# A change to a kernel

A Trainium2 kernel in Tile for eight cores. Each change is traced through the code before it is run; then its result is given, and at the end why.

## The inputs

From the reference program:

~~~python
D_MODEL = 2048
BATCH = 1
SEQ = 256
DEPTH = 1
CHUNK = 64
N_LEFT_CHUNKS = 8
BAND = (N_LEFT_CHUNKS + 1) * CHUNK
ATT_WIDTH = D_MODEL // 2
ATT_HEADS = 8
ATT_HEAD_DIM = ATT_WIDTH // ATT_HEADS
MAX_REL = 128
REL_SIZE = 2 * MAX_REL + 1
GRN_WIDTH = D_MODEL - ATT_WIDTH
GRN_HEADS = 8
GRN_KEY_DIM = GRN_WIDTH // GRN_HEADS
GRN_VAL_DIM = GRN_WIDTH // GRN_HEADS
MIX_WIDTH = ATT_WIDTH + GRN_WIDTH
IN_COLS = 3 * ATT_WIDTH + 4 * GRN_WIDTH
D_FF = -(-8 * D_MODEL // (3 * 256)) * 256
EPS = 1e-6
kernel_name = "hybrid_chunk_attn_hgrn2_block"
_drawn_inputs = setup_float32
def setup_float32(seed: int = 0) -> dict:
    key = jax.random.key(0)
    ks = jax.random.split(key, 16)
    f32 = jnp.float32
    x = jax.random.normal(ks[0], (BATCH, SEQ, D_MODEL), f32)
    norm1_gain = 1.0 + 0.02 * jax.random.normal(ks[1], (DEPTH, D_MODEL), f32)
    w_in = jax.random.normal(ks[2], (DEPTH, D_MODEL, IN_COLS), f32) * D_MODEL ** -0.5
    rel_bias = 0.1 * jax.random.normal(ks[3], (DEPTH, ATT_HEADS, REL_SIZE), f32)
    lower_bounds = 0.1 * jax.random.normal(ks[4], (DEPTH + 1, GRN_WIDTH), f32)
    grn_norm_gain = 1.0 + 0.02 * jax.random.normal(ks[5], (DEPTH, GRN_VAL_DIM), f32)
    attn_out_gain = 1.0 + 0.02 * jax.random.normal(ks[6], (DEPTH, ATT_WIDTH), f32)
    w_out = jax.random.normal(ks[7], (DEPTH, MIX_WIDTH, D_MODEL), f32) * MIX_WIDTH ** -0.5
    norm2_gain = 1.0 + 0.02 * jax.random.normal(ks[8], (DEPTH, D_MODEL), f32)
    w_gate = jax.random.normal(ks[9], (DEPTH, D_MODEL, D_FF), f32) * D_MODEL ** -0.5
    w_up = jax.random.normal(ks[10], (DEPTH, D_MODEL, D_FF), f32) * D_MODEL ** -0.5
    w_down = jax.random.normal(ks[11], (DEPTH, D_FF, D_MODEL), f32) * D_FF ** -0.5
    final_gain = 1.0 + 0.02 * jax.random.normal(ks[12], (D_MODEL,), f32)
    return {"x": x, "norm1_gain": norm1_gain, "w_in": w_in, "rel_bias": rel_bias,
            "lower_bounds": lower_bounds, "grn_norm_gain": grn_norm_gain,
            "attn_out_gain": attn_out_gain, "w_out": w_out, "norm2_gain": norm2_gain,
            "w_gate": w_gate, "w_up": w_up, "w_down": w_down, "final_gain": final_gain}
def setup_float32(seed=0):
    import zlib
    import numpy as np
    out = dict(_drawn_inputs(seed))
    spreads = {}
    factors = {'lower_bounds': 8.0,
     'grn_norm_gain': 6.814,
     'attn_out_gain': 4.566,
     'norm2_gain': 4.718,
     'final_gain': 2.903}
    for name, (base, spread) in spreads.items():
        noise = np.random.default_rng([zlib.crc32(name.encode()), seed]).standard_normal(out[name].shape)
        drawn = base * np.exp(spread * noise) if base else spread * noise
        out[name] = __import__('jax').numpy.asarray(drawn.astype(out[name].dtype))
    for name, factor in factors.items():
        out[name] = (out[name] * factor).astype(out[name].dtype)
    return out
def setup_inputs():
    return {k: jnp.asarray(v).astype(jnp.bfloat16) for k, v in setup_float32(0).items()}
~~~

## The kernel

This version passes the check below.

~~~python
import concourse.bass as bass
from concourse import mybir
BF = mybir.dt.bfloat16
F32 = mybir.dt.float32
U8 = mybir.dt.uint8
ACT = mybir.ActivationFunctionType
ALU = mybir.AluOpType
AXX = mybir.AxisListType.X
EPS = 1e-6
G8 = [list(range(8))]
A8 = ("core_a", "core_b", "hbm")
SCALE = 128 ** -0.5
SYNC = mybir.DependencyInfo(mybir.DependencyClass.Sync, mybir.DependencyReason.DATA)
def input_shard_spec():
    return {
        "rel_bias": (None, A8, None),
        "lower_bounds": (None, A8),
        "attn_out_gain": (None, A8),
        "w_out": (None, None, A8),
        "norm2_gain": (None, A8),
        "w_gate": (None, None, A8),
        "w_up": (None, None, A8),
        "w_down": (None, None, A8),
        "final_gain": (A8,),
    }
def kernel(tc, ins, outs):
    nc = tc.nc
    with tc.sbuf_pool(name="sb", bufs=1) as sb:
        with tc.manual_schedule():
            _body(tc, nc, ins, outs, sb)
def _body(tc, nc, ins, outs, sb):
    early = tc.psum_pool(name="ps", bufs=8)
    pp = early.__enter__()
    def bank(dt=F32):
        return pp.tile([128, 512 if dt == F32 else 1024], dt, name="bank", tag="bank")
    def T(name, shape, dt=BF, tag=None):
        return sb.tile(shape, dt, name=name, **({"tag": tag} if tag else {}))
    V, A, P, PE, SP = nc.vector, nc.scalar, nc.gpsimd, nc.tensor, nc.sync
    wm = T("wm", [128, 512])
    V.memset(wm[:].bitcast(F32), 0.0)
    def warm(n):
        wb = bank()
        for _ in range(n):
            PE.matmul(wb[:], lhsT=wm[:, 0:128], rhs=wm[:], start=True, stop=True)
    warm(8)
    inflight = []
    def load(out, in_, depth=4, after=(), eng=SP):
        i_ = eng.dma_start(out=out, in_=in_).ins
        deps = [d for d in after]
        if depth and len(inflight) >= depth:
            deps.append(inflight[-depth])
        for d in deps:
            tc.add_manual_dep(i_, d.name, SYNC, reason="load pacing")
        inflight.append(i_)
        return i_
    x = ins["x"][0]
    xs = T("xs", [128, 2, 2048])
    xsf = xs[:].rearrange("p h c -> p (h c)")
    xv = x.rearrange("(h p) c -> p h c", p=128)
    for c in range(4):
        load(xs[:, :, c * 512:(c + 1) * 512], xv[:, :, c * 512:(c + 1) * 512], depth=0)
    pid = SP.partition_id()
    par = pid % 2
    pr = pid // 2
    wv = ins["w_in"][0].rearrange("(k p) c -> p k c", p=128)
    winb = T("winb", [128, 3, 16, 256])
    win = [winb[:, r] for r in range(3)]
    wg_own = T("wgown", [128, 16, 128])
    tbase = [4096 - par * 1024, par * 1024, 5120 - par * 3072]
    qoff = [((pr + 3 - r) % 4) * 256 for r in range(3)]
    col = [SP.snap(tbase[r] + qoff[r]) for r in range(3)]
    gcol = SP.snap(pid * 128 + 6144)
    owncol = SP.snap(pid * 256)
    def load_win(r, k0, k1, **kw):
        load(win[r][:, k0:k1, :], wv[:, k0:k1, bass.ds(col[r], 256)], **kw)
    A.preload_act_table_set("natural_log_exp_and_others")
    g1r = T("g1r", [16, 128])
    A.dma_start(out=g1r[:], in_=ins["norm1_gain"][0].rearrange("(k p) -> k p", p=128))
    apid = A.partition_id()
    acol = A.snap((4096 - (apid % 2) * 1024) + ((apid // 2 + 3) % 4) * 256)
    for c in range(4):
        load(win[0][:, 4 * c:4 * c + 4, :], wv[:, 4 * c:4 * c + 4, bass.ds(acol, 256)], depth=0, eng=A)
    identf = T("identf", [128, 128], F32)
    P.memset(identf[:], 0.0)
    P.affine_select(out=identf[:], in_=identf[:], compare_op=ALU.not_equal, fill=1.0, base=0,
                    pattern=[[-1, 128]], channel_multiplier=1)
    ident = T("ident", [128, 128])
    V.tensor_copy(ident[:], identf[:])
    rext = nc.dram_tensor("rext", [512], BF)
    rb = ins["rel_bias"][0]
    P.dma_start(out=rext[0:257].rearrange("(o c) -> o c", o=1), in_=rb[0:1, 0:257])
    P.dma_start(out=rext[257:512].rearrange("(c o) -> c o", o=1), in_=rb[0:1, 256:257].broadcast_to([255, 1]))
    lbr = T("lbr", [128, 2])
    P.dma_start(out=lbr[:], in_=ins["lower_bounds"].rearrange("r p -> p r"))
    gn = T("gn", [128, 1])
    P.dma_start(out=gn[:], in_=ins["grn_norm_gain"].rearrange("o p -> p o"))
    ag = T("ag", [128, 1])
    P.dma_start(out=ag[:], in_=ins["attn_out_gain"].rearrange("o p -> p o"))
    g2 = T("g2", [128, 2])
    P.dma_start(out=g2[:], in_=ins["norm2_gain"][0].rearrange("(b p) -> p b", p=128))
    fg = T("fg", [128, 256])
    P.dma_start(out=fg[:], in_=ins["final_gain"][:].rearrange("(o c) -> o c", o=1).broadcast_to([128, 256]))
    anti = T("anti", [128, 128])
    P.memset(anti[:], 0.0)
    P.affine_select(out=anti[:], in_=anti[:], compare_op=ALU.not_equal, fill=128 ** 0.5, base=-127,
                    pattern=[[1, 128]], channel_multiplier=1)
    cmf = T("cmf", [128, 128], F32)
    P.memset(cmf[:], 1.0)
    P.affine_select(out=cmf[:], in_=cmf[:], compare_op=ALU.is_ge, fill=0.0, base=0,
                    pattern=[[1, 128]], channel_multiplier=-1)
    ones = T("ones", [128, 128])
    V.memset(ones[:], 1.0)
    ones8 = T("ones8", [8, 128], F32)
    V.memset(ones8[:], 1.0)
    epsb = T("epsb", [128, 1], F32)
    V.memset(epsb[:], EPS)
    g1p = bank(BF)
    PE.transpose(g1p[:, 0:16], g1r[:], ident[0:16, 0:16])
    g1 = T("g1", [128, 16], F32)
    V.tensor_copy(g1[:], g1p[:, 0:16])
    sndb = T("sndb", [128, 3, 8, 256])
    rcvb = T("rcvb", [128, 3072], F32)
    snd = [sndb[:, r] for r in range(3)]
    rcv = [rcvb[:, 1024 * r:1024 * r + 1024].bitcast(BF).rearrange("p (s t) -> p s t", s=8) for r in range(3)]
    for r in range(3):
        P.memset(snd[r].rearrange("p s t -> p (s t)").bitcast(F32), 0.0)
    hk = T("hk", [128, 2, 128])
    for b in range(2):
        src = rext[1 + 128 * b:1 + 128 * b + 128]
        P.dma_start(out=hk[:, b, :], in_=bass.AP(tensor=src.tensor, offset=src.offset, ap=[[1, 128], [1, 128]]))
    def rsqrt_mean(out, in_, n, tmp):
        p = out.shape[0]
        A.activation(tmp, in_, ACT.Ln, bias=epsb[0:p, :], scale=1.0 / n)
        A.activation(out, tmp, ACT.Exp, scale=-0.5)
    vpid = V.partition_id()
    vpr = vpid // 2
    vq = [V.snap(((vpr + 3 - r) % 4) * 2) for r in range(3)]
    vp = [V.snap(((vpr + r + 1) % 4) * 2) for r in range(3)]
    xt = T("xt", [128, 16, 256])
    xo = T("xo", [128, 2, 2, 128], F32)
    junk = xo[:, 0].rearrange("p b t -> p (b t)").bitcast(BF)
    loc = [None] + [T(f"loc{r}", [128, 2, 256]) for r in (1, 2)]
    mx = [T(f"mx{h}", [128, 2, 128]) for h in range(2)]
    mall = [T(f"mall{h}", [128, 8, 2, 128]) for h in range(2)]
    sa = [T(f"sa{h}", [1, 128], F32) for h in range(2)]
    saall = [T(f"saall{h}", [8, 128], F32) for h in range(2)]
    x2g = [T(f"x2g{h}", [128, 2, 128]) for h in range(2)]
    h2b = T("h2b", [128, 2, 8, 2, 128])
    h2 = [h2b[:, h] for h in range(2)]
    sx = [T(f"sx{h}", [1, 128], F32) for h in range(2)]
    sxall = [T(f"sxall{h}", [8, 128], F32) for h in range(2)]
    sndf = sndb[:].rearrange("p r s t -> p (r s t)")
    ff = [sndf[:, 768 * h:768 * h + 768].rearrange("p (n t) -> p n t", n=6) for h in range(2)]
    gsb, slb, usb = [sndf[:, 1536 * i:1536 * i + 1536].bitcast(F32).rearrange("p (n t) -> p n t", n=6)
                     for i in (1, 2, 3)]
    fall = [T(f"fall{h}", [128, 8, 5, 128]) for h in range(2)]
    fall5 = [mall[0][0:64, 4 * h:4 * h + 4].rearrange("p r s t -> p (r s t)").rearrange("p (r t) -> p r t", r=8)
             for h in range(2)]
    fin = [T(f"fin{h}", [128, 129], F32) for h in range(2)]
    finall = [rcvb[:, 1032 * h:1032 * h + 1032].rearrange("p (r c) -> p r c", r=8) for h in range(2)]
    wo = T("wo", [128, 16, 256])
    wov = ins["w_out"][0].rearrange("(k p) c -> p k c", p=128)
    wgu = T("wgu", [128, 16, 2, 704])
    gv = ins["w_gate"][0].rearrange("(k p) c -> p k c", p=128)
    uv = ins["w_up"][0].rearrange("(k p) c -> p k c", p=128)
    wl = xsf[:, 0:2048].rearrange("p (k c) -> p k c", k=16)
    wd = winb[:].rearrange("p r k c -> p (r k c)").rearrange("p (r b c) -> p r b c", r=8, b=6)
    dv = ins["w_down"][0].rearrange("(r q) c -> r q c", q=704)
    def load_gu(c0, c1, **kw):
        for c in range(c0, c1):
            load(wgu[:, 2 * c:2 * c + 2, 0, :], gv[:, 2 * c:2 * c + 2, :], **kw)
            load(wgu[:, 2 * c:2 * c + 2, 1, :], uv[:, 2 * c:2 * c + 2, :])
    shared = [t[:] for t in [rcvb] + mall + saall + [h2b] + sxall + fall]
    with tc.collective(replica_groups=G8, shared_outs=shared, sems=17) as cc:
        sems = list(cc.sems)
        def send(dst, src, pattern="R p f -> S p R f", a2a=False):
            s = sems.pop(0)
            kw = {"rearrange": pattern} if a2a else {"repeat": pattern}
            inc = cc.remote_dma_broadcast_einops(dst, src, remote_sem=s, **kw)
            return (s, inc, dst)
        def recv(tok):
            cc.wait_inc(tok[0], tok[1], acquire=[tok[2]])
        ss1 = T("ss1", [128, 2, 4], F32)
        pj = [None] * 3
        def proj(r, k0, k1):
            if k0 == 0:
                pj[r] = bank()
            for k in range(k0, k1):
                for b in range(2):
                    PE.matmul(pj[r][:, b * 256:(b + 1) * 256], lhsT=win[r][:, k, b * 128:(b + 1) * 128],
                              rhs=xt[:, k, :], start=(k == 0 and b == 0), stop=(k == 15), skip_group_check=True)
        for c in range(4):
            pt = bank(BF)
            ptv = pt[:].rearrange("p (k h t) -> p k h t", k=4, h=2)
            for k in range(4):
                for h in range(2):
                    cc_ = (4 * c + k) * 128
                    PE.transpose(ptv[:, k, h, :], xs[:, h, cc_:cc_ + 128], ident[:])
            V.tensor_tensor(xt[:, 4 * c:4 * c + 4, :], pt[:].rearrange("p (k t) -> p k t", k=4),
                            g1[:, 4 * c:4 * c + 4].unsqueeze(2).broadcast_to([128, 4, 256]), op=ALU.mult)
            for h in range(2):
                A.activation(junk, xs[:, h, c * 512:(c + 1) * 512], ACT.Square, accum_out=ss1[:, h, c:c + 1])
        proj(0, 0, 16)
        s1 = T("s1", [128, 2], F32)
        V.tensor_reduce(s1[:], ss1[:], axis=AXX, op=ALU.add)
        rs1 = T("rs1", [128, 2], F32)
        s1t = T("s1t", [128, 2], F32)
        rsqrt_mean(rs1[:], s1[:], 2048, s1t[:])
        rbp = bank()
        for h in range(2):
            PE.matmul(rbp[:, h * 128:(h + 1) * 128], lhsT=rs1[:, h:h + 1].broadcast_to([128, 128]),
                      rhs=identf[:], start=True, stop=True)
        rbc = T("rbc", [128, 256], F32)
        A.copy(rbc[:], rbp[:, 0:256])
        def evac(r):
            return V.tensor_tensor(snd[r][:, bass.ds(vq[r], 2), :], pj[r][:].rearrange("p (b t) -> p b t", b=2),
                                   rbc[:].unsqueeze(1).broadcast_to([128, 2, 256]), op=ALU.mult)
        for c in range(3):
            load_win(1, 4 * c, 4 * c + 4)
        e0 = evac(0)
        load_win(1, 12, 16, after=[e0.ins])
        for c in range(3):
            load_win(2, 4 * c, 4 * c + 4)
        a0 = send(rcv[0], snd[0], "R p S f -> S p R f", a2a=True)
        mq = T("mq", [1, 128])
        V.memset(mq[:], 0.0)
        V.memset(mq[:, 0:64], 1.0)
        mk = T("mk", [1, 128])
        V.memset(mk[:], 0.0)
        V.memset(mk[:, 64:128], -1e30)
        cm = T("cm", [128, 128], U8)
        V.tensor_copy(cm[:], cmf[:])
        V.memset(cm[0:64, 64:128], 0)
        cmask = T("cmask", [128, 256], F32)
        V.memset(cmask[:], 1.0)
        for c in range(4):
            V.memset(cmask[:, 64 * c:64 * c + 1], 0.0)
        at = T("at", [128, 2, 128])
        V.memset(at[:], 0.0)
        lbe = T("lbe", [128, 4], F32)
        V.tensor_tensor(lbe[:, 0:1], lbr[:, 1:2], lbr[:, 0:1], op=ALU.subtract)
        A.activation(lbe[:, 0:1], lbe[:, 0:1], ACT.Exp)
        V.tensor_scalar(lbe[:, 0:1], lbe[:, 0:1], 1.0, None, op0=ALU.add)
        V.reciprocal(lbe[:, 1:2], lbe[:, 0:1])
        V.tensor_scalar(lbe[:, 2:3], lbe[:, 1:2], -1.0, 1.0, op0=ALU.mult, op1=ALU.add)
        gnf = T("gnf", [128, 1], F32)
        V.tensor_copy(gnf[:], gn[:])
        agf = T("agf", [128, 1], F32)
        V.tensor_copy(agf[:], ag[:])
        g2f = T("g2f", [128, 2], F32)
        V.tensor_copy(g2f[:], g2[:])
        proj(1, 0, 16)
        e1 = evac(1)
        load_win(2, 12, 16, after=[e1.ins])
        load_wg = lambda c, **kw: load(wg_own[:, 4 * c:4 * c + 4, :], wv[:, 4 * c:4 * c + 4, bass.ds(gcol, 128)], **kw)
        xown_s = T("xown_s", [128, 2, 256])
        for c in range(3):
            load_wg(c)
        a1 = send(rcv[1], snd[1], "R p S f -> S p R f", a2a=True)
        proj(2, 0, 16)
        def sigmoid(out, in_):
            A.activation(out, in_, ACT.Exp, scale=-1.0)
            A.activation(out, out, ACT.Ln, bias=1.0)
            A.activation(out, out, ACT.Exp, scale=-1.0)
        f32t = lambda i: xsf[:, 512 * i:512 * i + 512].bitcast(F32)
        fs, ft, kt, lf, qs, enb, qf, kdf = [f32t(i) for i in range(8)]
        recv(a0)
        fq = T("fq", [128, 2, 256], F32)
        V.tensor_scalar(fq[:], rcv[0][:, bass.ds(vp[0], 2), :], -40.0, None, op0=ALU.max)
        sigmoid(fs, fq[:, 0, :])
        V.tensor_scalar(ft, fs, lbe[:, 2:3], lbe[:, 1:2], op0=ALU.mult, op1=ALU.add)
        A.activation(lf, ft, ACT.Ln)
        V.tensor_scalar(kt, ft, -1.0, 1.0, op0=ALU.mult, op1=ALU.add)
        bt = T("bt", [128, 256], F32)
        V.tensor_tensor_scan(bt[:], cmask[:], lf, 0.0, op0=ALU.mult, op1=ALU.add)
        sigmoid(qs, fq[:, 1, :])
        eb = T("eb", [128, 256], F32)
        A.activation(enb, bt[:], ACT.Exp, scale=-1.0)
        A.activation(eb[:], bt[:], ACT.Exp)
        recv(a1)
        V.tensor_copy(loc[1][:], rcv[1][:, bass.ds(vp[1], 2), :])
        qa, ka = loc[1][:, 0, :], loc[1][:, 1, :]
        kd = T("kd", [128, 256])
        V.tensor_tensor(kd[:], kt, enb, op=ALU.mult)
        V.tensor_tensor(qf, rcv[0][:, bass.ds(vp[0] + 1, 1), :].rearrange("p o t -> p (o t)"), qs, op=ALU.mult)
        qd = T("qd", [128, 256])
        V.tensor_tensor(qd[:], qf, eb[:], op=ALU.mult)
        kl = T("kl", [128, 256])
        V.tensor_tensor(kdf, kt, enb, op=ALU.mult)
        ebl = eb[:].rearrange("p (c t) -> p c t", c=4)[:, :, 63:64]
        V.tensor_tensor(kl[:].rearrange("p (c t) -> p c t", c=4), kdf.rearrange("p (c t) -> p c t", c=4),
                        ebl.broadcast_to([128, 4, 64]), op=ALU.mult)
        e2 = evac(2)
        a2 = send(rcv[2], snd[2], "R p S f -> S p R f", a2a=True)
        load_wg(3, after=[e2.ins])
        load(xown_s[:], xv[:, :, bass.ds(owncol, 256)])
        for c in (2, 3, 0, 1):
            load(wo[:, 4 * c:4 * c + 4, :], wov[:, 4 * c:4 * c + 4, :])
        load_gu(0, 1)
        scs = []
        for h in range(2):
            sc = bank()
            for kb in range(h + 1):
                o = sc[:, kb * 128:(kb + 1) * 128]
                PE.matmul(o, lhsT=qa[:, h * 128:(h + 1) * 128], rhs=ka[:, kb * 128:(kb + 1) * 128],
                          start=True, stop=False)
                PE.matmul(o, lhsT=hk[:, h - kb, :], rhs=anti[:], start=False, stop=(kb != h))
                if kb == h:
                    PE.matmul(o, lhsT=mq[:], rhs=mk[:], start=False, stop=True)
            scs.append(sc)
        aps = []
        for h in range(2):
            ap_ = bank()
            PE.matmul(ap_[:, 0:128], lhsT=kd[:, h * 128:(h + 1) * 128], rhs=qd[:, h * 128:(h + 1) * 128],
                      start=True, stop=True)
            aps.append(ap_)
        klp = bank(BF)
        for h in range(2):
            PE.transpose(klp[:, h * 128:(h + 1) * 128], kl[:, h * 128:(h + 1) * 128], ident[:])
        gp = bank()
        def gproj(k0, k1):
            for k in range(k0, k1):
                PE.matmul(gp[:, 0:256], lhsT=wg_own[:, k, :], rhs=xt[:, k, :], start=(k == 0), stop=(k == 15))
        gproj(0, 12)
        pe_, rsum = [], []
        nms = []
        for h in range(2):
            nk = 128 * (h + 1)
            nm = T(f"nm{h}", [128, 1], F32)
            V.tensor_reduce(nm[:], scs[h][:, 0:nk], axis=AXX, op=ALU.max, negate=True)
            V.tensor_scalar(nm[:], nm[:], SCALE, None, op0=ALU.mult)
            nms.append(nm)
        for h in range(2):
            nk = 128 * (h + 1)
            p_ = T(f"pe{h}", [128, nk], F32)
            rs_ = T(f"rsum{h}", [128, 1], F32)
            A.activation(p_[:], scs[h][:, 0:nk], ACT.Exp, bias=nms[h][:], scale=SCALE, accum_out=rs_[:])
            pe_.append(p_)
            rsum.append(rs_)
        for h in range(2):
            V.copy_predicated(at[:, h, :], cm[:], aps[h][:, 0:128])
        klt = T("klt", [128, 2, 128])
        V.tensor_copy(klt[:].rearrange("p h k -> p (h k)"), klp[:, 0:256])
        pbs = []
        for h in range(2):
            nk = 128 * (h + 1)
            rinv = T(f"rinv{h}", [128, 1], F32)
            V.reciprocal(rinv[:], rsum[h][:])
            pb = T(f"pb{h}", [128, nk])
            V.tensor_scalar(pb[:], pe_[h][:], rinv[:], None, op0=ALU.mult)
            pbs.append(pb)
        pts = []
        for h in range(2):
            nk = 128 * (h + 1)
            ptp = bank(BF)
            for kb in range(h + 1):
                PE.transpose(ptp[:, kb * 128:(kb + 1) * 128], pbs[h][:, kb * 128:(kb + 1) * 128], ident[:])
            pt_ = T(f"pt{h}", [128, nk])
            A.copy(pt_[:], ptp[:, 0:nk])
            pts.append(pt_)
        recv(a2)
        V.tensor_copy(loc[2][:], rcv[2][:, bass.ds(vp[2], 2), :])
        vtp = bank(BF)
        for i in range(2):
            for h in range(2):
                PE.transpose(vtp[:, (2 * i + h) * 128:(2 * i + h + 1) * 128],
                             loc[2][:, i, h * 128:(h + 1) * 128], ident[:])
        vt = T("vt", [128, 2, 2, 128])
        V.tensor_copy(vt[:].rearrange("p a b c -> p (a b c)"), vtp[:, 0:512])
        vi, va = vt[:, 0], vt[:, 1]
        up = [bank() for _ in range(2)]
        ub = lambda c: up[c % 2][:, (c // 2) * 128:(c // 2) * 128 + 128]
        for c in range(3):
            lo = 64 * (c % 2)
            PE.matmul(ub(c), lhsT=klt[lo:lo + 64, c // 2, :], rhs=vi[lo:lo + 64, c // 2, :],
                      start=True, stop=True)
        gproj(12, 16)
        gr = T("gr", [128, 256], F32)
        V.tensor_tensor(gr[:], gp[:, 0:256], rbc[:], op=ALU.mult)
        gc = T("gc", [128, 256], F32)
        V.tensor_scalar(gc[:], gr[:], -40.0, None, op0=ALU.max)
        gsg = T("gsg", [128, 256], F32)
        sigmoid(gsg[:], gc[:])
        sg = T("sg", [128, 256], F32)
        V.scalar_tensor_tensor(sg[:], in0=gr[:], scalar=gnf[:], in1=gsg[:], op0=ALU.mult, op1=ALU.mult)
        oa, og = [], []
        for h in range(2):
            o = bank()
            for kb in range(h + 1):
                PE.matmul(o[:, 0:128], lhsT=va[:, kb, :], rhs=pts[h][:, kb * 128:(kb + 1) * 128],
                          start=(kb == 0), stop=(kb == h))
            oa.append(o)
        stb = [T(f"stb{c}", [128, 128]) for c in range(3)]
        stf = [T(f"stf{c}", [128, 128], F32) for c in range(2)]
        A.copy(stb[0][:], ub(0))
        V.tensor_copy(stf[0][:], ub(0))
        V.scalar_tensor_tensor(stf[1][:], in0=stf[0][:], scalar=eb[:, 127:128], in1=ub(1), op0=ALU.mult, op1=ALU.add)
        V.scalar_tensor_tensor(stb[2][:], in0=stf[1][:], scalar=eb[:, 191:192], in1=ub(2), op0=ALU.mult, op1=ALU.add)
        A.copy(stb[1][:], stf[1][:])
        sts = [None] + stb
        sqa, sqo, osg = [], [], []
        for h in range(2):
            o = bank()
            PE.matmul(o[:, 0:128], lhsT=vi[:, h, :], rhs=at[:, h, :], start=True, stop=False)
            if h == 0:
                PE.matmul(o[:, 64:128], lhsT=sts[1][:], rhs=qd[:, 64:128], start=False, stop=True)
            else:
                PE.matmul(o[:, 0:64], lhsT=sts[2][:], rhs=qd[:, 128:192], start=False, stop=False)
                PE.matmul(o[:, 64:128], lhsT=sts[3][:], rhs=qd[:, 192:256], start=False, stop=True)
            og.append(o)
        a_sa, a_mx = [], []
        for h in range(2):
            q_ = T(f"sqa{h}", [128, 128])
            A.activation(q_[:], oa[h][:, 0:128], ACT.Square)
            sqa.append(q_)
            V.tensor_scalar(mx[h][:, 0, :], oa[h][:, 0:128], agf[:], None, op0=ALU.mult)
            q_ = T(f"sqo{h}", [128, 128])
            A.activation(q_[:], og[h][:, 0:128], ACT.Square)
            sqo.append(q_)
            o_ = T(f"osg{h}", [128, 128], F32)
            V.tensor_tensor(o_[:], og[h][:, 0:128], sg[:, h * 128:(h + 1) * 128], op=ALU.mult)
            osg.append(o_)
        for h in range(2):
            sso = bank()
            PE.matmul(sso[0:1, 128:256], lhsT=ones[:, 0:1], rhs=sqa[h][:], start=True, stop=True)
            PE.matmul(sso[:, 0:128], lhsT=ones[:], rhs=sqo[h][:], start=True, stop=True)
            rso = T(f"rso{h}", [128, 128], F32)
            rst = T(f"rst{h}", [128, 128], F32)
            V.tensor_copy(sa[h][:], sso[0:1, 128:256])
            rsqrt_mean(rso[:], sso[:, 0:128], 128, rst[:])
            m1 = V.tensor_tensor(mx[h][:, 1, :], osg[h][:], rso[:], op=ALU.mult)
            a_mx.append(send(mall[h][:].rearrange("p r a t -> p r (a t)"), mx[h][:].rearrange("p a t -> p (a t)")))
            a_sa.append(send(saall[h][:], sa[h][:], "R p f -> S (R p) f"))
        pxo = bank(BF)
        for h in range(2):
            for b in range(2):
                PE.transpose(pxo[:, (2 * h + b) * 128:(2 * h + b + 1) * 128],
                             xown_s[:, h, b * 128:(b + 1) * 128], ident[:])
        V.tensor_copy(xo[:].rearrange("p a b t -> p (a b t)"), pxo[:, 0:512])
        warm(7)
        gu = [(c, s_) for c in range(8) for s_ in (0, 1)]
        def load_gu2(n, **kw):
            for _ in range(n):
                c, s_ = gu.pop(0)
                load(wgu[:, 2 * c:2 * c + 2, s_, :], (gv, uv)[s_][:, 2 * c:2 * c + 2, :], **kw)
                kw.pop("after", None)
        gu.pop(0), gu.pop(0)
        load_gu2(2, after=[m1.ins])
        x2b, a_h2, a_sx, rrs = [], [], [], []
        for h in range(2):
            recv(a_mx[h])
            yo = bank()
            yv = yo[:].rearrange("p (s b t) -> p s b t", s=2, b=2)
            n = 0
            for s in (1, 0):
                for b in range(2):
                    for r in range(8):
                        PE.matmul(yv[:, s, b, :], lhsT=wo[:, 8 * s + r, b * 128:(b + 1) * 128],
                                  rhs=mall[h][:, r, s, :], start=(n == 0), stop=(r == 7), skip_group_check=True)
                        n += 1
                if s == 1:
                    recv(a_sa[h])
                    rp = bank()
                    PE.matmul(rp[:, 0:128], lhsT=ones8[:], rhs=saall[h][:], start=True, stop=True)
                    rr = T(f"rr{h}", [128, 2, 128], F32, tag="rr")
                    V.tensor_tensor(rr[:], yv[:, 1], xo[:, h], op=ALU.add)
            ra = T(f"ra{h}", [128, 128], F32)
            rat = T(f"rat{h}", [128, 128], F32)
            rsqrt_mean(ra[:], rp[:, 0:128], 1024, rat[:])
            ta = T(f"ta{h}", [128, 2, 128], F32, tag="ta")
            V.tensor_tensor(ta[:], yv[:, 0], ra[:].unsqueeze(1).broadcast_to([128, 2, 128]), op=ALU.mult)
            x2 = T(f"x2{h}", [128, 2, 128])
            V.tensor_tensor(x2[:], ta[:], rr[:], op=ALU.add)
            xg = V.tensor_tensor(x2g[h][:], x2[:], g2f[:].unsqueeze(2).broadcast_to([128, 2, 128]), op=ALU.mult)
            a_h2.append(send(h2[h].rearrange("p r a t -> p r (a t)"), x2g[h][:].rearrange("p a t -> p (a t)")))
            load_gu2(1 if h == 0 else 11, after=[xg.ins])
            sqx = T(f"sqx{h}", [128, 2, 128])
            A.activation(sqx[:], x2[:], ACT.Square)
            if h == 0:
                warm(1)
            ssx = bank()
            for b in range(2):
                PE.matmul(ssx[0:1, 0:128], lhsT=ones[:, 0:1], rhs=sqx[:, b, :], start=(b == 0), stop=(b == 1))
            V.tensor_copy(sx[h][:], ssx[0:1, 0:128])
            a_sx.append(send(sxall[h][:], sx[h][:], "R p f -> S (R p) f"))
            x2b.append(x2)
        for c in range(8):
            V.tensor_copy(wl[:, 2 * c:2 * c + 2, :].rearrange("p k (s f) -> p k s f", s=2),
                          wgu[:, 2 * c:2 * c + 2, :, 640:704])
        for r in range(8):
            load(wd[:, r, 0:5, :], dv[r, 0:640, :].rearrange("(b p) c -> p b c", p=128))
        load(wd[0:64, :, 5, :], dv[:, 640:704, :].rearrange("r p c -> p r c"))
        r2s = [T(f"r2{h}", [128, 128], F32) for h in range(2)]
        r2t = T("r2t", [128, 128], F32)
        def rstd2(h):
            recv(a_sx[h])
            rp = bank()
            PE.matmul(rp[:, 0:128], lhsT=ones8[:], rhs=sxall[h][:], start=True, stop=True)
            rsqrt_mean(r2s[h][:], rp[:, 0:128], 2048, r2t[:])
        def glu(h, gp_, up_, np_, f0, n):
            rb_ = r2s[h][0:np_, :].unsqueeze(1).broadcast_to([np_, n, 128])
            gs, sl, us = [t_[0:np_, f0:f0 + n, :] for t_ in (gsb, slb, usb)]
            V.tensor_tensor(gs, gp_.rearrange("p (n t) -> p n t", n=n), rb_, op=ALU.mult)
            A.activation(sl, gs, ACT.Silu)
            V.tensor_tensor(us, up_.rearrange("p (n t) -> p n t", n=n), rb_, op=ALU.mult)
            V.tensor_tensor(ff[h][0:np_, f0:f0 + n, :], us, sl, op=ALU.mult)
        def wcol(i, k):
            if i == 10:
                return wl[:, k, :]
            return wgu[:, k, i % 2, 128 * (i // 2):128 * (i // 2) + 128]
        a_ff, a_f5 = [], []
        def send_ff(h):
            a_ff.append(send(fall[h][:].rearrange("p r a t -> p r (a t)"), ff[h][:, 0:5, :].rearrange("p a t -> p (a t)")))
        def send_f5(h):
            a_f5.append(send(fall5[h], ff[h][0:64, 5, :]))
        early.__exit__(None, None, None)
        late = tc.psum_pool(name="ps2", bufs=1)
        pp = late.__enter__()
        bank = lambda: pp.tile([128, 512], F32, name="misc", tag="misc", bufs=2)
        bk = [pp.tile([128, 512], F32, name=f"fb{j}") for j in range(6)]
        order = (10, 8, 9, 0, 1, 2, 3, 4, 5, 6, 7)
        KB = 6
        def up_mm(i, k, h):
            c = (i % 2) * 256 + 128 * h
            PE.matmul(bk[i // 2][:, c:c + 128], lhsT=wcol(i, k), rhs=h2b[:, h, k // 2, k % 2, :],
                      start=(k == 0 and i % 2 == 0 and h == 0), stop=(k == 15), skip_group_check=True)
        for h in range(2):
            recv(a_h2[h])
            for k in range(KB):
                for i in range(10):
                    up_mm(i, k, h)
        for h in range(2):
            rstd2(h)
        A.preload_act_table_set("silu_and_others")
        for k in range(KB, 16):
            if k == 12:
                for kk in range(KB):
                    for h in range(2):
                        up_mm(10, kk, h)
            for i in order:
                if i == 10 and k < 12:
                    continue
                up_mm(i, k, 0)
            if k == 12:
                for kk in range(KB, 12):
                    up_mm(10, kk, 0)
        def blk(i, h, p0=0, p1=128):
            c = (i % 2) * 256 + 128 * h
            return bk[i // 2][p0:p1, c:c + 128]
        def glu_blk(h, j):
            if j == 5:
                glu(h, blk(10, h, 0, 64), blk(10, h, 64, 128), 64, 5, 1)
                send_f5(h)
            else:
                glu(h, blk(2 * j, h), blk(2 * j + 1, h), 128, j, 1)
        for j in (5, 4, 0, 1, 2, 3):
            glu_blk(0, j)
        send_ff(0)
        for j in (5, 4, 0, 1, 2, 3):
            for i in ((10,) if j == 5 else (2 * j, 2 * j + 1)):
                for k in range(KB, 16):
                    up_mm(i, k, 1)
            glu_blk(1, j)
        A.preload_act_table_set("natural_log_exp_and_others")
        send_ff(1)
        for h in range(2):
            yd = bank()
            o = yd[:, 0:256]
            for b in range(2):
                PE.matmul(yd[:, b * 128:(b + 1) * 128], lhsT=x2b[h][:, b, :], rhs=ident[:], start=(b == 0), stop=False,
                          skip_group_check=True)
            recv(a_f5[h])
            for r in range(8):
                PE.matmul(o, lhsT=fall5[h][:, r, :], rhs=wd[0:64, r, 5, :], start=False, stop=False,
                          skip_group_check=True)
            recv(a_ff[h])
            for r in range(8):
                for b in range(5):
                    PE.matmul(o, lhsT=fall[h][:, r, b, :], rhs=wd[:, r, b, :], start=False, stop=(r == 7 and b == 4),
                              skip_group_check=True)
            jk = T(f"jk{h}", [128, 256], F32, tag="jk")
            A.activation(jk[:], o, ACT.Square, accum_out=fin[h][:, 128:129])
            V.tensor_tensor(fin[h][:, 0:128].bitcast(BF), o, fg[:], op=ALU.mult)
            a_fin = send(finall[h], fin[h][:])
            recv(a_fin)
            sf = T(f"sf{h}", [128, 1], F32)
            V.tensor_reduce(sf[:], finall[h][:, :, 128:129].rearrange("p r o -> p (r o)"), axis=AXX, op=ALU.add)
            rf = T(f"rf{h}", [128, 1], F32)
            rft = T(f"rft{h}", [128, 1], F32)
            rsqrt_mean(rf[:], sf[:], 2048, rft[:])
            yo_ = xs[:, h, :].rearrange("p (r c) -> p r c", r=8)
            V.tensor_scalar(yo_, finall[h][:, :, 0:128].bitcast(BF), rf[:], None, op0=ALU.mult)
            SP.dma_start(out=outs[0][0, h * 128:(h + 1) * 128, :], in_=xs[:, h, :])
        late.__exit__(None, None, None)
~~~

## The check

Each version is built for the chip and then run in the instruction-level simulator with its race detector on. The run must end, and the outputs must be finite and agree with the reference within bounds. A version can fail by a data race, a semaphore race, a deadlock, NaN or inf, wrong values, a read of memory that it has not written, or a refusal by the build. The simulator fills memory that was never written with NaN and refuses most reads of bytes that still belong to an earlier tile. Tile gives a tile its slot at its first write; tiles of one tag take their slots in the order in which the code first writes them, while other ready work may be reordered; a deadlock over slots is found when the kernel is built. The race detector takes semaphore waits and drains, with what follows from them, as order. Queue order serves between TensorE's matmuls and transposes, except in the row-tile case below; on another engine it does not order a compute instruction's write after an earlier compute instruction's read, whatever the distance. It also counts as data races, when nothing orders them, two engines on one PSUM bank and 32-partition quadrant, reads included; two matmuls from different row tiles of one tiling mode into one bank and quadrant; and two Pool instructions in which different Q7 cores both read or both write the same 16 partitions, the cores being counted from each operand's start partition. A wait on an engine's compute instruction covers its earlier compute instructions. Most reads of SBUF or PSUM bytes last written under another tensor's name are refused, padding included.

## Change 1, to the kernel above

~~~diff
--- before.py
+++ after.py
@@ -42,7 +42,7 @@
         wb = bank()
         for _ in range(n):
             PE.matmul(wb[:], lhsT=wm[:, 0:128], rhs=wm[:], start=True, stop=True)
-    warm(8)
+    warm(5)
     inflight = []
     def load(out, in_, depth=4, after=(), eng=SP):
         i_ = eng.dma_start(out=out, in_=in_).ins
@@ -77,6 +77,7 @@
     g1r = T("g1r", [16, 128])
     A.dma_start(out=g1r[:], in_=ins["norm1_gain"][0].rearrange("(k p) -> k p", p=128))
     apid = A.partition_id()
+    aq = [A.snap(((apid // 2 + 3 - r) % 4) * 2) for r in range(3)]
     acol = A.snap((4096 - (apid % 2) * 1024) + ((apid // 2 + 3) % 4) * 256)
     for c in range(4):
         load(win[0][:, 4 * c:4 * c + 4, :], wv[:, 4 * c:4 * c + 4, bass.ds(acol, 256)], depth=0, eng=A)
@@ -201,20 +202,9 @@
             for h in range(2):
                 A.activation(junk, xs[:, h, c * 512:(c + 1) * 512], ACT.Square, accum_out=ss1[:, h, c:c + 1])
         proj(0, 0, 16)
-        s1 = T("s1", [128, 2], F32)
-        V.tensor_reduce(s1[:], ss1[:], axis=AXX, op=ALU.add)
-        rs1 = T("rs1", [128, 2], F32)
-        s1t = T("s1t", [128, 2], F32)
-        rsqrt_mean(rs1[:], s1[:], 2048, s1t[:])
-        rbp = bank()
-        for h in range(2):
-            PE.matmul(rbp[:, h * 128:(h + 1) * 128], lhsT=rs1[:, h:h + 1].broadcast_to([128, 128]),
-                      rhs=identf[:], start=True, stop=True)
-        rbc = T("rbc", [128, 256], F32)
-        A.copy(rbc[:], rbp[:, 0:256])
         def evac(r):
-            return V.tensor_tensor(snd[r][:, bass.ds(vq[r], 2), :], pj[r][:].rearrange("p (b t) -> p b t", b=2),
-                                   rbc[:].unsqueeze(1).broadcast_to([128, 2, 256]), op=ALU.mult)
+            A.copy(snd[r][:, bass.ds(aq[r] + 1, 1), :].rearrange("p o t -> p (o t)"), pj[r][:, 256:512])
+            return V.tensor_copy(snd[r][:, bass.ds(vq[r], 1), :].rearrange("p o t -> p (o t)"), pj[r][:, 0:256])
         for c in range(3):
             load_win(1, 4 * c, 4 * c + 4)
         e0 = evac(0)
@@ -222,6 +212,17 @@
         for c in range(3):
             load_win(2, 4 * c, 4 * c + 4)
         a0 = send(rcv[0], snd[0], "R p S f -> S p R f", a2a=True)
+        s1 = T("s1", [128, 2], F32)
+        V.tensor_reduce(s1[:], ss1[:], axis=AXX, op=ALU.add)
+        rs1 = T("rs1", [128, 2], F32)
+        s1t = T("s1t", [128, 2], F32)
+        rsqrt_mean(rs1[:], s1[:], 2048, s1t[:])
+        rbp = bank()
+        for h in range(2):
+            PE.matmul(rbp[:, h * 128:(h + 1) * 128], lhsT=rs1[:, h:h + 1].broadcast_to([128, 128]),
+                      rhs=identf[:], start=True, stop=True)
+        rbc = T("rbc", [128, 256], F32)
+        A.copy(rbc[:], rbp[:, 0:256])
         mq = T("mq", [1, 128])
         V.memset(mq[:], 0.0)
         V.memset(mq[:, 0:64], 1.0)
@@ -250,13 +251,6 @@
         g2f = T("g2f", [128, 2], F32)
         V.tensor_copy(g2f[:], g2[:])
         proj(1, 0, 16)
-        e1 = evac(1)
-        load_win(2, 12, 16, after=[e1.ins])
-        load_wg = lambda c, **kw: load(wg_own[:, 4 * c:4 * c + 4, :], wv[:, 4 * c:4 * c + 4, bass.ds(gcol, 128)], **kw)
-        xown_s = T("xown_s", [128, 2, 256])
-        for c in range(3):
-            load_wg(c)
-        a1 = send(rcv[1], snd[1], "R p S f -> S p R f", a2a=True)
         proj(2, 0, 16)
         def sigmoid(out, in_):
             A.activation(out, in_, ACT.Exp, scale=-1.0)
@@ -266,8 +260,18 @@
         fs, ft, kt, lf, qs, enb, qf, kdf = [f32t(i) for i in range(8)]
         recv(a0)
         fq = T("fq", [128, 2, 256], F32)
-        V.tensor_scalar(fq[:], rcv[0][:, bass.ds(vp[0], 2), :], -40.0, None, op0=ALU.max)
+        qr = T("qr", [128, 2, 256], F32)
+        rb2 = rbc[:].unsqueeze(1).broadcast_to([128, 2, 256])
+        V.tensor_tensor(qr[:], rcv[0][:, bass.ds(vp[0], 2), :], rb2, op=ALU.mult)
+        V.tensor_scalar(fq[:], qr[:], -40.0, None, op0=ALU.max)
         sigmoid(fs, fq[:, 0, :])
+        e1 = evac(1)
+        load_win(2, 12, 16, after=[e1.ins])
+        load_wg = lambda c, **kw: load(wg_own[:, 4 * c:4 * c + 4, :], wv[:, 4 * c:4 * c + 4, bass.ds(gcol, 128)], **kw)
+        xown_s = T("xown_s", [128, 2, 256])
+        for c in range(3):
+            load_wg(c)
+        a1 = send(rcv[1], snd[1], "R p S f -> S p R f", a2a=True)
         V.tensor_scalar(ft, fs, lbe[:, 2:3], lbe[:, 1:2], op0=ALU.mult, op1=ALU.add)
         A.activation(lf, ft, ACT.Ln)
         V.tensor_scalar(kt, ft, -1.0, 1.0, op0=ALU.mult, op1=ALU.add)
@@ -278,11 +282,18 @@
         A.activation(enb, bt[:], ACT.Exp, scale=-1.0)
         A.activation(eb[:], bt[:], ACT.Exp)
         recv(a1)
-        V.tensor_copy(loc[1][:], rcv[1][:, bass.ds(vp[1], 2), :])
+        V.tensor_tensor(loc[1][:], rcv[1][:, bass.ds(vp[1], 2), :], rb2, op=ALU.mult)
         qa, ka = loc[1][:, 0, :], loc[1][:, 1, :]
         kd = T("kd", [128, 256])
         V.tensor_tensor(kd[:], kt, enb, op=ALU.mult)
-        V.tensor_tensor(qf, rcv[0][:, bass.ds(vp[0] + 1, 1), :].rearrange("p o t -> p (o t)"), qs, op=ALU.mult)
+        e2 = evac(2)
+        a2 = send(rcv[2], snd[2], "R p S f -> S p R f", a2a=True)
+        load_wg(3, after=[e2.ins])
+        load(xown_s[:], xv[:, :, bass.ds(owncol, 256)])
+        for c in (2, 3, 0, 1):
+            load(wo[:, 4 * c:4 * c + 4, :], wov[:, 4 * c:4 * c + 4, :])
+        load_gu(0, 1)
+        V.tensor_tensor(qf, qr[:, 1, :], qs, op=ALU.mult)
         qd = T("qd", [128, 256])
         V.tensor_tensor(qd[:], qf, eb[:], op=ALU.mult)
         kl = T("kl", [128, 256])
@@ -290,13 +301,6 @@
         ebl = eb[:].rearrange("p (c t) -> p c t", c=4)[:, :, 63:64]
         V.tensor_tensor(kl[:].rearrange("p (c t) -> p c t", c=4), kdf.rearrange("p (c t) -> p c t", c=4),
                         ebl.broadcast_to([128, 4, 64]), op=ALU.mult)
-        e2 = evac(2)
-        a2 = send(rcv[2], snd[2], "R p S f -> S p R f", a2a=True)
-        load_wg(3, after=[e2.ins])
-        load(xown_s[:], xv[:, :, bass.ds(owncol, 256)])
-        for c in (2, 3, 0, 1):
-            load(wo[:, 4 * c:4 * c + 4, :], wov[:, 4 * c:4 * c + 4, :])
-        load_gu(0, 1)
         scs = []
         for h in range(2):
             sc = bank()
@@ -366,7 +370,9 @@
                 PE.transpose(vtp[:, (2 * i + h) * 128:(2 * i + h + 1) * 128],
                              loc[2][:, i, h * 128:(h + 1) * 128], ident[:])
         vt = T("vt", [128, 2, 2, 128])
-        V.tensor_copy(vt[:].rearrange("p a b c -> p (a b c)"), vtp[:, 0:512])
+        vtv = vtp[:, 0:512].rearrange("p (a b c) -> p a b c", a=2, b=2)
+        for h in range(2):
+            V.tensor_scalar(vt[:, :, h, :], vtv[:, :, h, :], rs1[:, h:h + 1], None, op0=ALU.mult)
         vi, va = vt[:, 0], vt[:, 1]
         up = [bank() for _ in range(2)]
         ub = lambda c: up[c % 2][:, (c // 2) * 128:(c // 2) * 128 + 128]
@@ -376,30 +382,33 @@
                       start=True, stop=True)
         gproj(12, 16)
         gr = T("gr", [128, 256], F32)
+        gc = T("gc", [128, 256], F32)
+        gsg = T("gsg", [128, 256], F32)
+        sg = T("sg", [128, 256], F32)
+        stb = [T(f"stb{c}", [128, 128]) for c in range(3)]
+        stf = [T(f"stf{c}", [128, 128], F32) for c in range(2)]
+        sts = [None] + stb
+        sqa = [T(f"sqa{h}", [128, 128]) for h in range(2)]
+        sqo = [T(f"sqo{h}", [128, 128]) for h in range(2)]
+        osg = [T(f"osg{h}", [128, 128], F32) for h in range(2)]
+        rso = [T(f"rso{h}", [128, 128], F32) for h in range(2)]
+        rst = [T(f"rst{h}", [128, 128], F32) for h in range(2)]
+        A.copy(stb[0][:], ub(0))
         V.tensor_tensor(gr[:], gp[:, 0:256], rbc[:], op=ALU.mult)
-        gc = T("gc", [128, 256], F32)
         V.tensor_scalar(gc[:], gr[:], -40.0, None, op0=ALU.max)
-        gsg = T("gsg", [128, 256], F32)
         sigmoid(gsg[:], gc[:])
-        sg = T("sg", [128, 256], F32)
+        V.tensor_copy(stf[0][:], ub(0))
+        V.scalar_tensor_tensor(stf[1][:], in0=stf[0][:], scalar=eb[:, 127:128], in1=ub(1), op0=ALU.mult, op1=ALU.add)
+        V.scalar_tensor_tensor(stb[2][:], in0=stf[1][:], scalar=eb[:, 191:192], in1=ub(2), op0=ALU.mult, op1=ALU.add)
+        V.tensor_copy(stb[1][:], stf[1][:])
         V.scalar_tensor_tensor(sg[:], in0=gr[:], scalar=gnf[:], in1=gsg[:], op0=ALU.mult, op1=ALU.mult)
-        oa, og = [], []
+        oa, og, ssb = [], [], []
         for h in range(2):
             o = bank()
             for kb in range(h + 1):
                 PE.matmul(o[:, 0:128], lhsT=va[:, kb, :], rhs=pts[h][:, kb * 128:(kb + 1) * 128],
                           start=(kb == 0), stop=(kb == h))
             oa.append(o)
-        stb = [T(f"stb{c}", [128, 128]) for c in range(3)]
-        stf = [T(f"stf{c}", [128, 128], F32) for c in range(2)]
-        A.copy(stb[0][:], ub(0))
-        V.tensor_copy(stf[0][:], ub(0))
-        V.scalar_tensor_tensor(stf[1][:], in0=stf[0][:], scalar=eb[:, 127:128], in1=ub(1), op0=ALU.mult, op1=ALU.add)
-        V.scalar_tensor_tensor(stb[2][:], in0=stf[1][:], scalar=eb[:, 191:192], in1=ub(2), op0=ALU.mult, op1=ALU.add)
-        A.copy(stb[1][:], stf[1][:])
-        sts = [None] + stb
-        sqa, sqo, osg = [], [], []
-        for h in range(2):
             o = bank()
             PE.matmul(o[:, 0:128], lhsT=vi[:, h, :], rhs=at[:, h, :], start=True, stop=False)
             if h == 0:
@@ -408,29 +417,21 @@
                 PE.matmul(o[:, 0:64], lhsT=sts[2][:], rhs=qd[:, 128:192], start=False, stop=False)
                 PE.matmul(o[:, 64:128], lhsT=sts[3][:], rhs=qd[:, 192:256], start=False, stop=True)
             og.append(o)
+            A.activation(sqo[h][:], og[h][:, 0:128], ACT.Square)
+            A.activation(sqa[h][:], oa[h][:, 0:128], ACT.Square)
+            V.tensor_scalar(mx[h][:, 0, :], oa[h][:, 0:128], agf[:], None, op0=ALU.mult)
+            V.tensor_tensor(osg[h][:], og[h][:, 0:128], sg[:, h * 128:(h + 1) * 128], op=ALU.mult)
         a_sa, a_mx = [], []
         for h in range(2):
-            q_ = T(f"sqa{h}", [128, 128])
-            A.activation(q_[:], oa[h][:, 0:128], ACT.Square)
-            sqa.append(q_)
-            V.tensor_scalar(mx[h][:, 0, :], oa[h][:, 0:128], agf[:], None, op0=ALU.mult)
-            q_ = T(f"sqo{h}", [128, 128])
-            A.activation(q_[:], og[h][:, 0:128], ACT.Square)
-            sqo.append(q_)
-            o_ = T(f"osg{h}", [128, 128], F32)
-            V.tensor_tensor(o_[:], og[h][:, 0:128], sg[:, h * 128:(h + 1) * 128], op=ALU.mult)
-            osg.append(o_)
-        for h in range(2):
             sso = bank()
-            PE.matmul(sso[0:1, 128:256], lhsT=ones[:, 0:1], rhs=sqa[h][:], start=True, stop=True)
             PE.matmul(sso[:, 0:128], lhsT=ones[:], rhs=sqo[h][:], start=True, stop=True)
-            rso = T(f"rso{h}", [128, 128], F32)
-            rst = T(f"rst{h}", [128, 128], F32)
-            V.tensor_copy(sa[h][:], sso[0:1, 128:256])
-            rsqrt_mean(rso[:], sso[:, 0:128], 128, rst[:])
-            m1 = V.tensor_tensor(mx[h][:, 1, :], osg[h][:], rso[:], op=ALU.mult)
+            ssb.append(bank())
+            PE.matmul(ssb[h][0:1, 0:128], lhsT=ones[:, 0:1], rhs=sqa[h][:], start=True, stop=True)
+            rsqrt_mean(rso[h][:], sso[:, 0:128], 128, rst[h][:])
+            V.tensor_copy(sa[h][:], ssb[h][0:1, 0:128])
+            a_sa.append(send(saall[h][:], sa[h][:], "R p f -> S (R p) f"))
+            m1 = V.tensor_tensor(mx[h][:, 1, :], osg[h][:], rso[h][:], op=ALU.mult)
             a_mx.append(send(mall[h][:].rearrange("p r a t -> p r (a t)"), mx[h][:].rearrange("p a t -> p (a t)")))
-            a_sa.append(send(saall[h][:], sa[h][:], "R p f -> S (R p) f"))
         pxo = bank(BF)
         for h in range(2):
             for b in range(2):
@@ -449,30 +450,31 @@
         x2b, a_h2, a_sx, rrs = [], [], [], []
         for h in range(2):
             recv(a_mx[h])
-            yo = bank()
-            yv = yo[:].rearrange("p (s b t) -> p s b t", s=2, b=2)
-            n = 0
+            yv = [bank()[:, 0:256].rearrange("p (b t) -> p b t", b=2) for _ in range(2)]
             for s in (1, 0):
                 for b in range(2):
                     for r in range(8):
-                        PE.matmul(yv[:, s, b, :], lhsT=wo[:, 8 * s + r, b * 128:(b + 1) * 128],
-                                  rhs=mall[h][:, r, s, :], start=(n == 0), stop=(r == 7), skip_group_check=True)
-                        n += 1
+                        PE.matmul(yv[s][:, b, :], lhsT=wo[:, 8 * s + r, b * 128:(b + 1) * 128],
+                                  rhs=mall[h][:, r, s, :], start=(r == 0), stop=(r == 7))
                 if s == 1:
                     recv(a_sa[h])
                     rp = bank()
                     PE.matmul(rp[:, 0:128], lhsT=ones8[:], rhs=saall[h][:], start=True, stop=True)
                     rr = T(f"rr{h}", [128, 2, 128], F32, tag="rr")
-                    V.tensor_tensor(rr[:], yv[:, 1], xo[:, h], op=ALU.add)
+                    V.tensor_tensor(rr[:], yv[1], xo[:, h], op=ALU.add)
+                    rrg = T(f"rrg{h}", [128, 2, 128], F32, tag="rrg")
+                    V.tensor_tensor(rrg[:], rr[:], g2f[:].unsqueeze(2).broadcast_to([128, 2, 128]), op=ALU.mult)
             ra = T(f"ra{h}", [128, 128], F32)
             rat = T(f"rat{h}", [128, 128], F32)
             rsqrt_mean(ra[:], rp[:, 0:128], 1024, rat[:])
             ta = T(f"ta{h}", [128, 2, 128], F32, tag="ta")
-            V.tensor_tensor(ta[:], yv[:, 0], ra[:].unsqueeze(1).broadcast_to([128, 2, 128]), op=ALU.mult)
+            V.tensor_tensor(ta[:], yv[0], ra[:].unsqueeze(1).broadcast_to([128, 2, 128]), op=ALU.mult)
+            for b in range(2):
+                xg = V.scalar_tensor_tensor(x2g[h][:, b, :], in0=ta[:, b, :], scalar=g2f[:, b:b + 1], in1=rrg[:, b, :],
+                                            op0=ALU.mult, op1=ALU.add)
+            a_h2.append(send(h2[h].rearrange("p r a t -> p r (a t)"), x2g[h][:].rearrange("p a t -> p (a t)")))
             x2 = T(f"x2{h}", [128, 2, 128])
             V.tensor_tensor(x2[:], ta[:], rr[:], op=ALU.add)
-            xg = V.tensor_tensor(x2g[h][:], x2[:], g2f[:].unsqueeze(2).broadcast_to([128, 2, 128]), op=ALU.mult)
-            a_h2.append(send(h2[h].rearrange("p r a t -> p r (a t)"), x2g[h][:].rearrange("p a t -> p (a t)")))
             load_gu2(1 if h == 0 else 11, after=[xg.ins])
             sqx = T(f"sqx{h}", [128, 2, 128])
             A.activation(sqx[:], x2[:], ACT.Square)
~~~

### Trace

1. Hunks in order.
   - `warm(8)` becomes `warm(5)`: the first `bank` tile.
   - `aq` is added: three snapped values on the scalar engine.
   - `evac` now splits its work: ScalarE copies `pj[r][:, 256:512]`, VectorE copies `pj[r][:, 0:256]`, without `rbc`.
   - The `s1`/`rs1`/`rbp`/`rbc` block moves below `a0`.
   - `e1`, `load_win(2, 12, 16, ...)`, `load_wg` and `a1` move from before `proj(2, 0, 16)` to after `sigmoid(fs, ...)`.
   - `qr` and `rb2` are added; `fq` reads `qr`; `loc[1]` is scaled by `rb2`.
   - `e2`, `a2` and their loads move up; `qf` reads `qr`.
   - `vt` is scaled by `rs1` per token half.
   - The gate, state and output blocks are reordered; `ssb` adds a bank per half; the `sa` send precedes the `mx` send.
   - `yo` becomes two banks in `yv`; `rrg` is added; `x2g` is made from `ta` and `rrg`.

2. `warm(5)`: five matmuls write one bank from `wm`, which `V.memset` fills. Nothing reads that bank. Only the duration changes.

3. `aq`: `((apid // 2 + 3 - r) % 4) * 2` gives 0, 2, 4 or 6, the same formula as `vq`. With `bass.ds(aq[r] + 1, 1)` the largest index is 7 in an axis of 8. For core 0 and r = 0 it is 6, so VectorE writes slot 6 and ScalarE slot 7. The old code wrote slots 6 and 7 together, so the layout is kept.

4. Do the two reads in `evac` collide on a PSUM bank? Both halves belong to one 2 KiB bank, and reads against reads count. They belong to one tile, however, and Tile serializes a same-bank pair of two engines within a tensor. Dependencies are tracked in program order, so VectorE waits for ScalarE. The operands are legal: both engines may read PSUM and write bf16 to SBUF. The send reads all of `snd[r]` and so depends on both writes.

5. Moved `rbc`: is each use after its write? `rbc` is written by `A.copy(rbc[:], rbp[:, 0:256])` below `a0`, before `recv(a0)` and `qr`. `rs1` is written there too, before `vt`. Both are ahead of their first reads.

6. The moved load. Which loads write `win[2]`, and where does `proj(2, 0, 16)` stand? First the writers. After `a0`'s setup, `for c in range(3): load_win(2, 4 * c, 4 * c + 4)` runs with c = 0, 1, 2, and covers k = 0..3, 4..7 and 8..11. The remaining k = 12..15 come only from `load_win(2, 12, 16, after=[e1.ins])`. The `wv` loads on the scalar queue write `win[0]` alone, and `load_win(1, ...)` writes `win[1]`.

7. Now the reader. After the change the text is `proj(1, 0, 16)`, then directly `proj(2, 0, 16)`, then `sigmoid`'s definition, `recv(a0)`, `qr`, `fq`, `sigmoid(fs, ...)`, `e1 = evac(1)`, and then `load_win(2, 12, 16, after=[e1.ins])`. In `proj`, the trip k = 0 uses `win[2][:, 0, 0:128]`, which was loaded. The trip k = 11 uses `win[2][:, 11, ...]`, also loaded. The trip k = 12 takes `lhsT=win[r][:, k, b * 128:(b + 1) * 128]`, that is `winb[:, 2, 12, 0:128]`, and no earlier line writes it. The last trip, k = 15, is the same.

8. Could something order the load before those matmuls anyway? Tile takes dependencies from the order in which instructions are traced. The read precedes the write, so the edge is write-after-read: the DMA waits for the matmuls. The manual dependency on `e1` delays the DMA further, and `e1` waits on `recv(a0)`. No edge makes the matmuls wait for that DMA.

9. Have those bytes any other earlier content? `winb` has its own tag and one slot. `wd` is a view of the same tile, and its loads come after the `x2g` loop, far later. So `winb[:, 2, 12:16, :]`, 4 × 256 × 2 = 2048 bytes per partition, has never been written when TensorE reads it, on any schedule. The simulator holds NaN there. `pj[2]` accumulates all sixteen k, so both column blocks become NaN; they would then pass through `evac(2)`, `a2`, `loc[2]` and `vt`. The read itself is the first event.

10. Is there a wait cycle beside this? `e1` needs `pj[1]`, whose weights `win[1]` are all loaded earlier; `recv(a0)` needs `e0` on every core. The load waits on `e1` and blocks nothing that `e1` needs. No cycle appears.

11. Moved `load_wg`: `wg_own` is filled for c = 0..3 before `gproj(0, 12)`, and `xown_s` is loaded before `pxo`. Only `win[2]` lost its order.

12. Scaling algebra. `rbc` holds the token's factor along the free axis, which matches `rcv` blocks of feature by token. In `vtp` the partition is the token, so `rs1[:, h:h + 1]` fits as the scalar. Each of q, k, f, v and gate is scaled once.

13. Banks. At `gp`, `sc0`, `sc1`, `ap0`, `ap1`, `klp` and `gp` are live: six. Around the output block, `up0`, `up1`, `oa0`, `og0`, `oa1` and `og1` make six. `yv` takes two and `rp` one, after the last reads of those six. Eight slots suffice. In `yv[s]` the b = 1 group starts after the b = 0 group has ended, so clearing the bits costs nothing; the Trainium skill's PSUM page says that `first_mm` clears bits and leaves data.

14. Space: `qr` adds 2048 bytes and `rrg` 1024. Summing every tile, each padded to 32 bytes, gives about 209,696 before and 212,768 after, against about 208 KiB. It fits narrowly, if nothing else takes space.

15. Weighing. The narrow space sum is a possible refusal and not a shown one. The read of `win[2]` at k = 12..15 before its only load is certain on every schedule and every core. The forecast is a read of never-written memory; the NaN that follows is its consequence.

Verdict before the run: it reads memory that it has not written, or goes out of bounds (chance of passing: 3 in 100).

### Result

The version read memory that it had not written, or went out of bounds.

~~~text
concourse.bass_interp.WorkerFailure: Worker process crashed during simulation: 1 (exit code 1), 2 (exit code 1), 3 (exit code 1), 4 (exit code 1), 5 (exit code 1), 6 (exit code 1), 7 (exit code 1), 8 (exit code 1)
Worker 1 raised RuntimeError: Attempt to read data for sbuf tensor winb_117 (id: 8) accessed memory that's uninitialized
(The other workers' errors are in this exception's `raised`, and on stderr.)
~~~

## Trying a fix

Steps 6 to 9 found this fault: `winb_117` is the tile behind `win[2]`, read by `proj(2, 0, 16)` at k = 12..15 before `load_win(2, 12, 16, after=[e1.ins])`. A repair must load that chunk first; `range(4)` does so without making TensorE wait for `recv(a0)`.

~~~diff
--- before.py
+++ after.py
@@ -210,5 +210,5 @@
         e0 = evac(0)
         load_win(1, 12, 16, after=[e0.ins])
-        for c in range(3):
+        for c in range(4):
             load_win(2, 4 * c, 4 * c + 4)
         a0 = send(rcv[0], snd[0], "R p S f -> S p R f", a2a=True)
@@ -267,5 +267,4 @@
         sigmoid(fs, fq[:, 0, :])
         e1 = evac(1)
-        load_win(2, 12, 16, after=[e1.ins])
         load_wg = lambda c, **kw: load(wg_own[:, 4 * c:4 * c + 4, :], wv[:, 4 * c:4 * c + 4, bass.ds(gcol, 128)], **kw)
         xown_s = T("xown_s", [128, 2, 256])
~~~

The fourth trip writes k = 12..15 before `proj(2, 0, 16)` is traced, so TensorE waits for that DMA. It is paced by the load of `win[1]` that waits for `e0`, which is already traced, so no cycle arises. No tile, bank or semaphore is added, and the narrow space sum already passed the build. The later `load_wg` loads lose their wait for `e1`, but write fresh tiles. A hidden race around the split `evac` remains the chief risk. Chance of passing: 86 in 100.

The patched version passed the check.

The pass confirms that the refused read is gone and that no second fault lay behind it in this check; it was not run on a chip. The patch cures the fault. It gives up the tie of the last `win[2]` load to `e1`. The forecast's "lose their wait for `e1`" is loose: the first three `load_wg` loads had no such dependency, only the load on SP's queue ahead of them. The split `evac` passed as part of the whole and is not proven alone.

## Why change 1 failed

Tile draws dependencies from the order in which instructions are traced. A load written below its reader becomes a write that waits for that reader, and no edge runs the other way. The rule comes from the code's order and Tile's dependency tracking; the message confirms the refused read of `winb` but gives no index. The patch changes only where the load of k = 12..15 is written and its wait for `e1`, and it passed, so the unwritten bytes were those of that chunk.

In the kernel before change 1 the load stood before `proj(2, 0, 16)`, and that protected the read.

A chip would be harmed too (not run): the projection's last four k blocks would multiply whatever SBUF held, giving wrong values without an error.

The trace in hindsight. The forecast was right, and steps 6 to 9 decided it.

Step 6 misplaces the loop in "After `a0`'s setup": it is written before `a0 = send(...)`, after `e0` and the last `load_win(1, ...)`. This does not change what the loop fills.

Step 8 is imprecise in "`e1` waits on `recv(a0)`". That call executes nothing and makes later accesses of `rcv[0]` wait for the count, and `evac(1)` touches only `pj[1]` and `snd[1]`. At most, queue order holds it back: its VectorE copy stands behind `qr`, which does read `rcv[0]`, and its ScalarE copy behind `sigmoid(fs, ...)`, which reads `fq`. The missing edge from the load to the matmuls does not depend on this.

The result settles that the build accepted the version, so the narrow space sum of step 14 was no refusal. The patched version keeps the same tiles and also fits. Step 14's totals were given without the addition behind them; their difference, 3072 bytes, agrees with `qr` at 2048 and `rrg` at 1024.

To carry over. When a change moves a load issued in pieces below other code in a Tile kernel, list which index range each piece fills and check that every piece is still written above the first loop that reads that range. An `after=` dependency only delays the load and never makes a reader written earlier wait for it.
